# A change to a kernel

A Trainium2 kernel in raw Bass. Each change is traced through the code before it is run; then its result is given, and at the end why.

## The inputs

From the reference program:

~~~python
D_MODEL = 1024
BATCH = 1
SEQ = 256
DEPTH = 2
D_FF = 2816
NORM_EPS = 1e-6
N_BRANCH = 4
GDN_HEADS = 4
GDN_DK = 64
GDN_DV = 64
GDN_CONV = 4
GDN_CHUNK = 64
S5_GROUPS = 16
S5_GROUP_WIDTH = 16
S5_STATE = 64
S5_WIDTH = S5_GROUPS * S5_GROUP_WIDTH
LRU_WIDTH = 256
LRU_BLOCKS = 4
LRU_BLOCK_WIDTH = LRU_WIDTH // LRU_BLOCKS
LRU_CONV = 4
LRU_C = 8.0
RET_HEADS = 4
RET_DK = 64
RET_DV = 64
RET_CHUNK = 128
ROPE_BASE = 10000.0
BRANCH_WIDTH = 256
IN_SPLITS = (
    GDN_HEADS * (2 * GDN_DK + GDN_DV),
    GDN_HEADS * GDN_DV,
    GDN_HEADS,
    GDN_HEADS,
    S5_WIDTH,
    LRU_WIDTH,
    LRU_WIDTH,
    RET_HEADS * RET_DK,
    RET_HEADS * RET_DK,
    RET_HEADS * RET_DV,
    RET_HEADS * RET_DV,
    N_BRANCH * D_MODEL,
)
N_IN = sum(IN_SPLITS)
kernel_name = "hybrid_gdn_s5_rglru_retnet_macaron"
F32 = jnp.float32
~~~

The reference program's inputs, by name, type and shape:

~~~text
x: float32 [1, 256, 1024]
positions: int32 [1, 256]
ffn1_norm: float32 [2, 1024]
ffn1_w_gate: float32 [2, 1024, 2816]
ffn1_w_up: float32 [2, 1024, 2816]
ffn1_w_down: float32 [2, 2816, 1024]
mix_norm: float32 [2, 1024]
w_in: float32 [2, 1024, 6920]
gdn_conv_w: float32 [2, 4, 768]
gdn_a_log: float32 [2, 4]
gdn_dt_bias: float32 [2, 4]
gdn_norm_w: float32 [2, 64]
s5_lambda_re: float32 [2, 16, 64]
s5_lambda_im: float32 [2, 16, 64]
s5_b_re: float32 [2, 16, 64, 16]
s5_b_im: float32 [2, 16, 64, 16]
s5_c_re: float32 [2, 16, 16, 64]
s5_c_im: float32 [2, 16, 16, 64]
s5_d: float32 [2, 16, 16]
s5_log_dt: float32 [2, 16]
s5_w_glu: float32 [2, 256, 256]
s5_b_glu: float32 [2, 256]
lru_conv_w: float32 [2, 4, 256]
lru_conv_b: float32 [2, 256]
lru_w_a: float32 [2, 4, 64, 64]
lru_b_a: float32 [2, 256]
lru_w_i: float32 [2, 4, 64, 64]
lru_b_i: float32 [2, 256]
lru_lambda: float32 [2, 256]
ret_norm_w: float32 [2, 256]
w_branch: float32 [2, 4, 256, 1024]
w_out: float32 [2, 1024, 1024]
ffn2_norm: float32 [2, 1024]
ffn2_w_gate: float32 [2, 1024, 2816]
ffn2_w_up: float32 [2, 1024, 2816]
ffn2_w_down: float32 [2, 2816, 1024]
final_norm: float32 [1024]
~~~

## The kernel

This version passes the check below. Parts that the changes do not touch are left out, as marked.

~~~python
import math
import numpy as np
import concourse.bass as bass
from concourse import mybir
from contextlib import ExitStack
F32 = mybir.dt.float32
F32R = mybir.dt.float32r
ALU = mybir.AluOpType
ACT = mybir.ActivationFunctionType
P = 128
SEQ, DM, DFF, DEPTH = 256, 1024, 2816, 2
KD = DM // P
MF = DFF // P
NB = 4
NH, DH = 4, 64
NCH = SEQ // 64
NST = 8
EPS = 1e-6
RAW_SLOTS = 3
SLOTS = 4
SLOT = 1024
LEVELS = 6
GELU_C = math.sqrt(2.0 / math.pi)
TWO_PI = 2.0 * math.pi
ROUND = 12582912.0
GRID = 384.0
PI_C = [float(np.float32(x)) for x in (6.28125, 0.0019350051879882812, 3.0199159819567e-07)]
PI_SAFE = 3.1415925
SIN_SCALE = 6.283185
PCOLS = {}
_at = 0
for _name, _n in [("n1", 8), ("nm", 8), ("n2", 8), ("gconv", 24), ("dtb", 1), ("alog", 1), ("gnorm", 1),
                  ("lre", 8), ("lim", 8), ("ldt", 8), ("s5d", 2), ("bglu", 2), ("lconv", 8), ("lcb", 2),
                  ("lba", 2), ("lbi", 2), ("lam", 2), ("rnorm", 2), ("sbr", 256), ("sbi", 256),
                  ("scr", 256), ("sci", 256), ("wglu", 512), ("wa", 256), ("wi", 256)]:
    PCOLS[_name] = (_at, _at + _n)
    _at += _n
NPAR = _at
CCOLS = {}
_at = 0
for _name, _n in [("ident", 128), ("one", 1), ("bo", 128), ("incl", 128), ("lev", 128 * LEVELS), ("perm", 128),
                  ("rmask", 4 * 256),
                  ("freq", 1), ("fnorm", 8)]:
    CCOLS[_name] = (_at, _at + _n)
    _at += _n
NCST = _at
PROJ = ["ba", "qkv0", "qkv1", "qkv2", "lx", "ly", "su", "z", "rq", "rk", "rg", "rv"]
SLAB = 53152
DOWN_K = [(0, 8), (8, 15), (15, 22)]
def _pieces():
    out = []
    def pair(name):
        out.extend([(f"{name}.0", 8, None), (f"{name}.1", 8, name)])
    def ffn(f):
        for m in range(MF):
            pair(f"gu{f}_{m}")
        for j in range(4):
            for o in range(2):
                for n, (a, b) in enumerate(DOWN_K):
                    out.append((f"dn{f}_{j}.{3 * o + n}", b - a, f"dn{f}_{j}" if (o, n) == (1, 2) else None))
# ... lines 61 to 74 left out
PIECES = _pieces()
PIECE_INDEX = {name: i for i, (name, _, _) in enumerate(PIECES)}
UNIT_PIECES = {}
for _i, (_name, _, _) in enumerate(PIECES):
    UNIT_PIECES.setdefault(_name.split(".")[0], []).append(_i)
UNIT_ORDER = list(UNIT_PIECES)
PIECE_AT = {}
_at = 0
for _name, _n, _ in PIECES:
    PIECE_AT[_name] = _at
    _at += P * P * _n
LAYER_FLOATS = _at
MAIN = ([("ssq1", "act")] + [(f"gu1_{m}", "dve") for m in range(MF)] + [(f"dn1_{j}", "dve") for j in range(4)]
        + [("ssqm", "act")] + [(n, "act") for n in PROJ] + [(f"g{i}", "act") for i in range(16)]
        + [(f"mg{m}{ab}", "dve") for m in range(KD) for ab in "ab"] + [(f"wo{i}", "dve") for i in range(4)]
        + [("ssq2", "act")] + [(f"gu2_{m}", "dve") for m in range(MF)] + [(f"dn2_{j}", "dve") for j in range(4)])
LEVEL_UNITS = [()] + [("xt", "ty")] * (LEVELS - 2) + [("ty",)]
SIDE = ([("lr", "act"), ("li", "act"), ("l2q", "act"), ("l2k", "act"), ("rowt", "act"), ("ktr", "dve"), ("vtr", "dve"),
         ("eb", "act")]
# ... lines 94 to 105 left out
    def __init__(self, order, banks):
        self.order, self.banks = order, banks
        self.index = {name: i for i, (name, _) in enumerate(order)}
    def bank(self, name):
        return self.banks[self.index[name] % len(self.banks)]
    def ready(self, name):
        return self.index[name] + 1
    def previous(self, name):
        i = self.index[name] - len(self.banks)
        return self.order[i] if i >= 0 else None
    def taken(self, name):
        i = self.index[name]
        return sum(1 for _, e in self.order[:i + 1] if e == self.order[i][1])
def trunk(nc, weights, params, consts, positions, x_in, y_out):
    ctx = ExitStack()
    with ctx:
        base = -(-nc.sbuf_base // 32) * 32
        ctx.enter_context(nc.sbuf_tensor("slab", [P, SLAB + 8], F32))
        place = {"": 0}
        def sb(name, cols, dt=F32, over=None, skip=0):
            if over is None:
                place[name] = place[""]
                place[""] += -(-cols // 8) * 8
                assert place[""] <= SLAB, place[""]
            else:
                place[name] = place[over] + skip
            return nc.alloc_sbuf_tensor_at(name, [P, cols], dt, offset=base + 4 * place[name])
        def two(name, n=2, t=SEQ, dt=F32, over=None, skip=0):
            return sb(name, n * t, dt, over, skip)[:].rearrange("p (k t) -> p k t", k=n)
        x = sb("x", KD * SEQ)[:].rearrange("p (k t) -> p k t", k=KD)
        xh, xl = two("xh", KD, dt=F32R), two("xl", KD, dt=F32R)
        raw = sb("raw", RAW_SLOTS * SLOT)
        whi, wlo = sb("whi", SLOTS * SLOT, F32R), sb("wlo", SLOTS * SLOT, F32R)
# ... lines 139 to 150 left out
        ret = two("ret", 8)
        rq, rk, rg, rv = (ret[:, 2 * i:2 * i + 2, :] for i in range(4))
        flat8 = two("flat8", 8)
# ... lines 154 to 156 left out
        def mats(i):
            return big[:, i * 8 * P:(i + 1) * 8 * P].rearrange("p (h t j c) -> p h t j c", h=2, t=2, j=2)
        dec, attn, low, my, mx, mt = (mats(i) for i in range(6))
# ... lines 160 to 167 left out
        tmpA, tmpB, tmpC, tmpD, tmpE, tmpF = (two("tmp" + c) for c in "ABCDEF")
# ... lines 169 to 178 left out
        psum = [ctx.enter_context(nc.psum_tensor(f"bank{i}", [P, 512], F32)) for i in range(8)]
        main = Units(MAIN, psum[0:4])
        side = Units(SIDE, psum[4:7])
        ybank = psum[7]
        once = {n: nc.alloc_semaphore(n) for n in ("loads", "pre_dve", "pre_act", "pre_pool", "fin_dve", "fin_act",
                                                   "fin_pe", "stored")}
        per_layer = {}
        def S(name):
            if name not in per_layer:
                per_layer[name] = nc.alloc_semaphore(name)
            return per_layer[name]
        def par_(name, a=0, b=None):
            lo, hi = PCOLS[name]
            return par[:, lo + a:(lo + b if b is not None else hi)]
        def cst_(name, a=0, b=None):
            lo, hi = CCOLS[name]
            return cst[:, lo + a:(lo + b if b is not None else hi)]
        def halves(ap, n=2):
            return ap.rearrange("p (k t) -> p k t", k=n)
        def over(ap, n):
            return ap.unsqueeze(1).to_broadcast([P, n, ap.shape[-1]])
# ... lines 200 to 209 left out
        hba, hbi, hbg = small[:, 156:158], small[:, 158:160], small[:, 160:162]
        sp4, ly_, ls_, ls2, lq = (small[:, 162 + 2 * i:164 + 2 * i] for i in range(5))
        def piece_used(i):
            if PIECES[i][2]:
                return S("main"), main.ready(PIECES[i][2])
            return S("part"), sum(1 for _, _, unit in PIECES[:i + 1] if unit is None)
        def slot(ring, i):
            s0 = (i % (RAW_SLOTS if ring is raw else SLOTS)) * SLOT
            return ring[:, s0:s0 + P * PIECES[i][1]]
        def r32(ap):
            return ap.bitcast(F32)
        with nc.Block() as block:
            @block.sync
            def _(sp):
                sp.dma_start(cst[:], consts).then_inc(once["loads"], 16)
                sp.dma_start(ropec.bitcast(mybir.dt.int32), positions).then_inc(once["loads"], 16)
                sp.dma_start(x, x_in).then_inc(once["loads"], 16)
            @block.gpsimd
            def _(pool):
                nc.gpsimd.memset(qkvp[:, :, 0:3], 0.0)
                nc.gpsimd.memset(lxp[:, :, 0:3], 0.0)
                nc.gpsimd.memset(rows, 0.0)
                nc.gpsimd.memset(eps_col, EPS).then_inc(once["pre_pool"], 1)
            @block.vector
            def _(dve):
                n = [0]
                def link(ins):
                    n[0] += 1
                    ins.then_inc(once["pre_dve"], 1)
                    dve.wait_ge(once["pre_dve"], n[0])
                ang, t, r = tmpA[:, 0, :], tmpA[:, 1, :], tmpB[:, 0, :]
                dve.wait_ge(once["loads"], 48)
                link(nc.vector.tensor_copy(ang, ropec.bitcast(mybir.dt.int32)))
                link(nc.vector.tensor_scalar(ang, ang, cst_("freq"), None, ALU.mult))
                for out, quarter in ((tmpC[:, 0, :], 0.0), (tmpC[:, 1, :], 0.25)):
                    link(nc.vector.tensor_scalar(t, ang, 1.0 / TWO_PI, quarter, ALU.mult, ALU.add))
                    link(nc.vector.tensor_scalar(t, t, ROUND, -ROUND, ALU.add, ALU.add))
                    link(nc.vector.scalar_tensor_tensor(r, t, -PI_C[0], ang, ALU.mult, ALU.add))
                    link(nc.vector.scalar_tensor_tensor(r, t, -PI_C[1], r, ALU.mult, ALU.add))
                    link(nc.vector.scalar_tensor_tensor(r, t, -PI_C[2], r, ALU.mult, ALU.add))
                    link(nc.vector.tensor_scalar(r, r, quarter * TWO_PI, PI_SAFE, ALU.add, ALU.min))
                    link(nc.vector.tensor_scalar(out, r, -PI_SAFE, None, ALU.max))
            @block.scalar
            def _(act):
                act.wait_ge(once["pre_dve"], 2 + 2 * 7)
                nc.scalar.activation(ropes, tmpC[:, 0, :], ACT.Sin)
                nc.scalar.activation(ropec, tmpC[:, 1, :], ACT.Sin).then_inc(once["pre_act"], 1)
        with nc.Fori(0, DEPTH) as layer:
            with nc.Block() as block:
                @block.sync
                def _(sp):
                    sp.dma_start(par[:], params[bass.ds(layer, 1), :, :].rearrange("a p n -> (a p) n")).then_inc(S("par"), 16)
                    for i, (name, n, _) in enumerate(PIECES):
                        if i >= RAW_SLOTS:
                            sp.wait_ge(S("low"), i - RAW_SLOTS + 1)
                        at = PIECE_AT[name]
                        src = weights[bass.ds(layer, 1), at:at + P * P * n].rearrange("a (p n) -> (a p) n", p=P)
                        sp.dma_start(slot(raw, i), src).then_inc(S(f"raw{i % RAW_SLOTS}"), 16)
                @block.tensor
                def _(pe):
                    mm = nc.tensor.matmul
                    def piece(name):
                        i = PIECE_INDEX[name]
                        pe.wait_ge(S("low"), i + 1)
                        return [slot(ring, i).rearrange("p (k m) -> p k m", m=P) for ring in (whi, wlo)]
                    def product(out, w, a, start, stop):
                        mm(out, w[0], a[0], start=start, stop=False)
                        mm(out, w[0], a[1], start=False, stop=False)
                        return mm(out, w[1], a[0], start=False, stop=stop)
                    def main_bank(name):
                        if main.previous(name):
                            who = main.previous(name)
                            pe.wait_ge(S(f"main_{who[1]}"), main.taken(who[0]))
                        return main.bank(name)
                    def side_bank(name):
                        if side.previous(name):
                            who = side.previous(name)
                            pe.wait_ge(S(f"side_{who[1]}"), side.taken(who[0]))
                        return side.bank(name)
                    def ssq(unit, which):
                        ps = main_bank(unit)
                        for k in range(KD):
                            if k % 2 == 0:
                                pe.wait_ge(S("squares"), which * 4 + k // 2 + 1)
                            last = mm(ps[:, 0:SEQ], ones, squared[:, k, :], start=(k == 0), stop=(k == KD - 1))
                        last.then_inc(S("main"), 1)
                    def pair(unit, normed=None, merged=False):
                        ps = main_bank(unit)
                        for o in range(len(UNIT_PIECES[unit])):
                            wh, wl = piece(f"{unit}.{o}")
                            for k in range(KD):
                                if normed is not None and o == 0:
                                    pe.wait_ge(S("normed"), normed * KD + k + 1)
                                last = product(ps[:, o * SEQ:(o + 1) * SEQ], (wh[:, k, :], wl[:, k, :]), (xh[:, k, :], xl[:, k, :]),
                                               k == 0, k == KD - 1)
                            if o == 0 and unit != "ba":
                                last.then_inc(S("part"), 1)
                        last.then_inc(S("main"), 1)
                    def ffn(f, which):
                        for m in range(MF):
                            pair(f"gu{f}_{m}", which if m == 0 else None)
                        for j in range(4):
                            unit = f"dn{f}_{j}"
                            ps = main_bank(unit)
                            for o in range(2):
                                for n, (k0, k1) in enumerate(DOWN_K):
                                    wh, wl = piece(f"{unit}.{3 * o + n}")
                                    for m in range(k0, k1):
                                        if j == 0 and o == 0:
                                            pe.wait_ge(S("hidden"), MF * (f - 1) + m + 1)
                                        last = product(ps[:, o * SEQ:(o + 1) * SEQ], (wh[:, m - k0, :], wl[:, m - k0, :]),
                                                       (hh[:, m, :], hl[:, m, :]), m == 0, m == MF - 1)
                                    if (o, n) != (1, 2):
                                        last.then_inc(S("part"), 1)
                            last.then_inc(S("main"), 1)
# ... lines 325 to 331 left out
                    for o in range(2):
                        wh, wl = piece(f"rv.{o}")
                        for j in range(2):
                            c, q = slice(j * P, (j + 1) * P), j * SEQ + o * P
                            for k in range(KD):
                                last = product(ps[:, q:q + P], (xh[:, k, c], xl[:, k, c]), (wh[:, k, :], wl[:, k, :]), k == 0, k == KD - 1)
                        last.then_inc(S("main" if o else "part"), 1)
                    def gate(i):
                        pair(f"g{i}")
# ... lines 341 to 375 left out
                    def over_all(unit, row, hp):
                        ps = side_bank(unit)
                        for t in range(2):
                            h = 2 * t + hp
                            last = mm(ps[:, t * SEQ:(t + 1) * SEQ], ident[:, row + h:row + h + 1].to_broadcast([P, P]), rows, start=True, stop=True)
                        last.then_inc(S("side"), 1)
                    def against_k(unit, q0, hp):
                        ps = side_bank(unit)
                        r = slice(64 * hp, 64 * hp + 64)
                        for t in range(2):
                            for j in range(2):
                                c = slice(j * P, (j + 1) * P)
                                o = (t * 2 + j) * P
                                last = mm(ps[:, o:o + P], qkv[r, 2 + t, c], qkv[r, q0 + t, c], start=True, stop=True)
                        last.then_inc(S("side"), 1)
# ... lines 391 to 400 left out
                    def s5_in(s):
                        ps = side_bank(f"pq{s}")
                        r, c = slice(32 * (s % 4), 32 * (s % 4) + 32), (s // 4) * P
                        mm(ps[:, 0:SEQ], par_("sbr", c, c + P)[r], su[r, s // 4, :], start=True, stop=True)
                        mm(ps[:, SEQ:512], par_("sbi", c, c + P)[r], su[r, s // 4, :], start=True, stop=True).then_inc(S("side"), 1)
                    def s5_out(s):
                        pe.wait_ge(S("s5x"), s + 1)
                        q = 32 * (s % 4)
                        o = ybank[q:q + 32, (s // 4) * SEQ:(s // 4 + 1) * SEQ]
                        xs = (tmpE, tmpF)[s % 2]
                        mm(o, par_("scr", s * 32, s * 32 + 32), xs[:, 0, :], start=True, stop=False, tile_position=(0, q))
                        mm(o, par_("sci", s * 32, s * 32 + 32), xs[:, 1, :], start=False, stop=True, tile_position=(0, q)).then_inc(S("s5y"), 1)
# ... lines 413 to 471 left out
                    def state_up(n):
                        j, r = n // 2, slice(64 * (n % 2), 64 * (n % 2) + 64)
                        if n == 0:
                            pe.wait_ge(S("side_act"), side.taken("u"))
                        else:
                            pe.wait_ge(S("side_dve"), side.taken(f"ws{n}"))
                        ps = side_bank(f"su{n}")
                        for t in range(2):
                            last = mm(ps[:, t * P:(t + 1) * P], kdec[r, j, t * P:(t + 1) * P], uu[r, j, t * P:(t + 1) * P], start=True, stop=True)
                        last.then_inc(S("side"), 1)
# ... lines 482 to 494 left out
                    def scores(h):
                        t, r = h // 2, slice(64 * (h % 2), 64 * (h % 2) + 64)
                        ps = side_bank(f"sc{h}")
                        mm(ps[:, 0:SEQ], rk[r, t, 0:P], rq[r, t, :], start=True, stop=True)
                        mm(ps[:, SEQ:384], rk[r, t, P:SEQ], rq[r, t, P:SEQ], start=True, stop=True).then_inc(S("side"), 1)
# ... lines 500 to 555 left out
                                n = 2 * ab + n2
                                for k in range(2):
                                    last = product(ps[:, n2 * SEQ:(n2 + 1) * SEQ], (wh[:, 2 * n + k, :], wl[:, 2 * n + k, :]),
                                                   (brh[:, n, k, :], brl[n][:, k, :]), k == 0, k == 1)
                            last.then_inc(S("main"), 1)
                    for i in range(4):
                        pair(f"wo{i}", normed=2 if i == 0 else None)
                    ssq("ssq2", 2)
                    ffn(2, 3)
                @block.scalar
                def _(act):
                    A = nc.scalar.activation
                    chain = [0]
                    def link(ins):
                        chain[0] += 1
                        ins.then_inc(S("act"), 1)
                        act.wait_ge(S("act"), chain[0])
                    split = [0]
                    def split_to(n):
                        for i in range(split[0], min(n, len(PIECES))):
                            act.wait_ge(S(f"raw{i % RAW_SLOTS}"), 16 * (i // RAW_SLOTS + 1))
                            if i >= SLOTS:
                                act.wait_ge(*piece_used(i - SLOTS))
                            A(slot(whi, i), slot(raw, i), ACT.Copy).then_inc(S("high"), 1)
                        split[0] = max(split[0], n)
                    def ahead(unit):
                        split_to(UNIT_PIECES[unit][-1] + 3)
                    def square(which, j):
                        if which:
                            act.wait_ge(S("main_dve"), main.taken((f"dn1_{j}", f"wo{j}")[which - 1]))
                        A(squared[:, 2 * j:2 * j + 2, :], x[:, 2 * j:2 * j + 2, :], ACT.Square).then_inc(S("squares"), 1)
                    def high_inputs(which):
                        src = ret if which == 2 else flat8
                        for k in range(KD):
                            if which == 2:
                                ahead(f"mg{k}")
                            act.wait_ge(S("xf"), which * KD + k + 1)
                            A(xh[:, k, :], src[:, k, :], ACT.Copy).then_inc(S("xh"), 1)
                    def rms(unit, which):
                        act.wait_ge(S("main"), main.ready(unit))
                        A(tmpA[:, 0, :], main.bank(unit)[:, 0:SEQ], ACT.Sqrt, bias=eps_col, scale=1.0 / DM).then_inc(S("main_act"), 1)
                        high_inputs(which)
                    def high_hidden(f, m):
                        act.wait_ge(S("main_dve"), main.taken(f"gu{f}_{m}"))
                        A(hh[:, m, :], tmpC[:, m % 2, :], ACT.Copy).then_inc(S("hh"), 1)
                    def silus(f, ms):
                        for m in ms:
                            ahead(f"gu{f}_{m}")
                            act.wait_ge(S("main"), main.ready(f"gu{f}_{m}"))
                            if m >= 2:
                                act.wait_ge(S("main_dve"), main.taken(f"gu{f}_{m - 2}"))
                            A(tmpB[:, m % 2, :], main.bank(f"gu{f}_{m}")[:, 0:SEQ], ACT.Silu).then_inc(S(f"silu{f}"), 1)
                            if m:
                                high_hidden(f, m - 1)
                        if m == MF - 1:
                            high_hidden(f, m)
# ... lines 612 to 638 left out
                    act.wait_ge(S("main"), main.ready("ba"))
                    A(tmpB[:, 0, :], main.bank("ba")[:, 0:SEQ], ACT.Identity, bias=par_("dtb")).then_inc(S("main_act"), 1)
                    act.wait_ge(S("main_act"), main.taken("ba"))
                    link(A(tmpF[:, 0, :], tmpB[:, 0, :], ACT.Abs))
# ... lines 643 to 670 left out
                    def gate(i):
                        ahead(f"g{i}")
                        act.wait_ge(S("main"), main.ready(f"g{i}"))
                        if i == 11:
                            act.wait_ge(S("s5x"), 8)
                        if i == 15:
                            act.wait_ge(S("branch2"), 1)
                        A(gates[:, 2 * i:2 * i + 2, :], halves(main.bank(f"g{i}")[:]), ACT.Tanh, scale=0.5).then_inc(S("main_act"), 1)
# ... lines 679 to 696 left out
                    act.wait_ge(S("gelu_in"), 1)
                    A(tmpD, tmpD, ACT.Tanh, scale=GELU_C).then_inc(S("gelu_t"), 1)
                    act.wait_ge(S("side"), side.ready("eb"))
                    A(egb, halves(side.bank("eb")[:]), ACT.Exp).then_inc(S("side_act"), 1)
# ... lines 701 to 706 left out
                    for lv in range(LEVELS):
                        for hp in range(2):
                            act.wait_ge(S("side"), side.ready(f"t{hp}_{lv}"))
                            A(flat(mt if lv else mx)[:, hp, :], side.bank(f"t{hp}_{lv}")[:], ACT.Identity).then_inc(S("side_act"), 1)
                        gate(5 + lv)
                    act.wait_ge(S("side"), side.ready("u"))
# ... lines 713 to 716 left out
                    def inter(n):
                        act.wait_ge(S("side"), side.ready(f"oi{n}"))
                        A(go[:, :, 64 * n:64 * n + 64], halves(side.bank(f"oi{n}")[:, 0:P]), ACT.Identity).then_inc(S("side_act"), 1)
                    gate(12)
                    inter(1)
                    act.wait_ge(S("rotated"), 2)
                    A(tmpA, rg, ACT.Tanh, scale=0.5).then_inc(S("rgt"), 1)
                    gate(13)
                    inter(2)
                    act.wait_ge(S("side"), side.ready("ro"))
                    A(tmpB, halves(side.bank("ro")[:]), ACT.Identity).then_inc(S("side_act"), 1)
                    gate(14)
                    inter(3)
                    act.wait_ge(S("side_dve"), side.taken("rm"))
                    A(tmpC, tmpB, ACT.Square).then_inc(S("ro_sq"), 1)
                    gate(15)
                    act.wait_ge(S("side_dve"), side.taken("oa1"))
                    A(tmpD, go, ACT.Square).then_inc(S("go_sq"), 1)
                    act.wait_ge(S("side"), side.ready("rv2"))
                    A(tmpC, halves(side.bank("rv2")[:]), ACT.Sqrt, bias=eps_col).then_inc(S("side_act"), 1)
                    act.wait_ge(S("side"), side.ready("gs"))
                    A(tmpD, halves(side.bank("gs")[:]), ACT.Sqrt, bias=eps_col).then_inc(S("side_act"), 1)
                    act.wait_ge(S("s5gin"), 1)
                    A(tmpE, tmpE, ACT.Tanh, scale=GELU_C).then_inc(S("s5gt"), 1)
                    act.wait_ge(S("side"), side.ready("glu"))
                    A(tmpF[:, 0, :], side.bank("glu")[:, 0:SEQ], ACT.Tanh, scale=0.25, bias=hbg[:, 0:1])
                    A(tmpF[:, 1, :], side.bank("glu")[:, SEQ:512], ACT.Tanh, scale=0.25, bias=hbg[:, 1:2]).then_inc(S("side_act"), 1)
                    high_inputs(2)
                    for i in range(4):
                        ahead(f"wo{i}")
                        square(2, i)
                    rms("ssq2", 3)
                    silus(2, range(MF))
                    for j in range(4):
                        ahead(f"dn2_{j}")
                @block.gpsimd
                def _(pool):
                    tt = nc.gpsimd.tensor_tensor
                    def level_blocks(lv):
                        for hp in range(2):
                            if lv == 0:
                                pool.wait_ge(S("side_dve"), side.taken(f"qk{hp}"))
                            elif lv == 1:
                                pool.wait_ge(S("y_first"), hp + 1)
                            else:
                                pool.wait_ge(S("side"), side.ready(f"t{hp}_{lv - 1}"))
                            tt(lowc[:, hp].rearrange("p t j c -> p (t j) c"), low[:, hp].rearrange("p t j c -> p (t j) c"),
                               over(cst_("lev", lv * P, (lv + 1) * P), 4), ALU.mult).then_inc(S("lowc"), 1)
                    def s5_back(s):
                        ss, xs = (tmpC, tmpD)[s % 2], (tmpE, tmpF)[s % 2]
                        pool.wait_ge(S("s5s"), s + 1)
                        if s >= 1:
                            pool.wait_ge(S("s5x"), s)
                        if s >= 2:
                            pool.wait_ge(S("s5y"), s - 1)
                        tt(xs, ss, over(cosE[:, s, :], 2), ALU.mult)
                        tt(s5n, ss, over(sinE[:, s, :], 2), ALU.mult).then_inc(S("pool"), 1)
                        pool.wait_ge(S("pool"), s + 1)
                        tt(xs[:, 0, :], xs[:, 0, :], s5n[:, 1, :], ALU.subtract)
                        tt(xs[:, 1, :], xs[:, 1, :], s5n[:, 0, :], ALU.add).then_inc(S("s5x"), 1)
                    ts = nc.gpsimd.tensor_scalar
                    ta, tb, tok = turns_a, turns_b, over(tmpF[:, 0, :], 8)
                    chain = [0]
                    def link(ins):
                        chain[0] += 1
                        ins.then_inc(S("turn_step"), 1)
                        pool.wait_ge(S("turn_step"), chain[0])
                    pool.wait_ge(S("normed"), KD)
                    pool.wait_ge(S("pang"), 1)
                    pool.wait_ge(S("tokens"), 1)
                    link(tt(ta, tok, sm["t1"].unsqueeze(2).to_broadcast([P, 8, SEQ]), ALU.mult))
                    link(ts(tb, ta, ROUND, -ROUND, ALU.add, ALU.add))
                    link(tt(ta, ta, tb, ALU.subtract))
                    link(tt(tb, tok, sm["phl"].unsqueeze(2).to_broadcast([P, 8, SEQ]), ALU.mult))
                    link(tt(tb, ta, tb, ALU.add))
                    link(ts(ta, tb, ROUND, -ROUND, ALU.add, ALU.add))
                    tt(ta, tb, ta, ALU.subtract).then_inc(S("turns"), 1)
                    pool.wait_ge(S("turns"), 1)
                    link(ts(tb, tb, 0.25, None, ALU.add))
                    pool.wait_ge(S("tables"), 1)
                    link(ts(ta, tb, ROUND, -ROUND, ALU.add, ALU.add))
                    tt(tb, tb, ta, ALU.subtract).then_inc(S("turns"), 1)
                    level_blocks(0)
                    for hp in range(2):
                        pool.wait_ge(S("lowc"), hp + 1)
                        tt(my[:, hp].rearrange("p t j c -> p (t j) c"), over(ident, 4), lowc[:, hp].rearrange("p t j c -> p (t j) c"),
                           ALU.subtract).then_inc(S("y_first"), 1)
                    for lv in range(LEVELS):
                        if lv + 1 < LEVELS:
                            level_blocks(lv + 1)
                        if lv + 2 == LEVELS:
                            pool.wait_ge(S("lowc"), 2 * LEVELS)
                            nc.gpsimd.memset(state, 0.0).then_inc(S("state_zero"), 1)
                        if lv < 4:
                            s5_back(2 * lv)
                            s5_back(2 * lv + 1)
                @block.vector
                def _(dve):
                    V = nc.vector
                    chain = [0]
                    def link(ins):
                        chain[0] += 1
                        ins.then_inc(S("dve"), 1)
                        dve.wait_ge(S("dve"), chain[0])
                    split = [0]
                    def split_to(n):
                        for i in range(split[0], min(n, len(PIECES))):
                            dve.wait_ge(S("high"), i + 1)
                            V.tensor_tensor(slot(wlo, i), slot(raw, i), r32(slot(whi, i)), ALU.subtract).then_inc(S("low"), 1)
                        split[0] = max(split[0], n)
                    def ahead(unit):
                        split_to(UNIT_PIECES[unit][-1] + 3)
                    def low_input(which, k):
                        src = ret if which == 2 else flat8
                        dve.wait_ge(S("xh"), which * KD + k + 1)
                        V.tensor_tensor(xl[:, k, :], src[:, k, :], r32(xh[:, k, :]), ALU.subtract).then_inc(S("normed"), 1)
                    def normed(unit, which, wname):
                        dve.wait_ge(S("main_act"), main.taken(unit))
                        link(V.reciprocal(tmpA[:, 1, :], tmpA[:, 0, :]))
                        for k in range(KD):
                            V.scalar_tensor_tensor(flat8[:, k, :], x[:, k, :], par_(wname, k, k + 1), tmpA[:, 1, :], ALU.mult, ALU.mult).then_inc(S("xf"), 1)
                            if k:
                                low_input(which, k - 1)
                        low_input(which, KD - 1)
                    def low_hidden(f, m):
                        dve.wait_ge(S("hh"), MF * (f - 1) + m + 1)
                        V.tensor_tensor(hl[:, m, :], tmpC[:, m % 2, :], r32(hh[:, m, :]), ALU.subtract).then_inc(S("hidden"), 1)
                    def up(f, ms):
                        for m in ms:
                            ahead(f"gu{f}_{m}")
                            dve.wait_ge(S(f"silu{f}"), m + 1)
                            if m >= 2:
                                dve.wait_ge(S("hidden"), MF * (f - 1) + m - 1)
                            ps = main.bank(f"gu{f}_{m}")
                            V.tensor_tensor(tmpC[:, m % 2, :], tmpB[:, m % 2, :], ps[:, SEQ:512], ALU.mult).then_inc(S("main_dve"), 1)
                            if m:
                                low_hidden(f, m - 1)
                        if m == MF - 1:
                            low_hidden(f, m)
                    def down(units, scale):
                        for j, unit in enumerate(units):
                            ahead(unit)
                            dve.wait_ge(S("main"), main.ready(unit))
                            V.scalar_tensor_tensor(x[:, 2 * j:2 * j + 2, :], halves(main.bank(unit)[:]), scale, x[:, 2 * j:2 * j + 2, :],
                                                   ALU.mult, ALU.add).then_inc(S("main_dve"), 1)
                    split_to(2)
                    dve.wait_ge(S("par"), 16)
# ... lines 864 to 877 left out
                    link(V.tensor_scalar(sm["t1"], sm["ph"], GRID, -GRID, ALU.add, ALU.add))
                    V.tensor_tensor(sm["phl"], sm["ph"], sm["t1"], ALU.subtract).then_inc(S("pang"), 1)
                    dve.wait_ge(S("pang"), 1)
                    up(1, range(0, 3))
# ... lines 882 to 1017 left out
                    def cols(r, j):
                        return rowT[:, j, 32 * r:32 * r + 4].unsqueeze(2).to_broadcast([P, 4, DH])
                    def heads(ap):
                        return ap.rearrange("p (h d) -> p h d", h=4)
# ... lines 1022 to 1034 left out
                    def branch(n, src):
                        link(V.tensor_copy(brh[:, n], src))
                        V.tensor_tensor(brl[n], src, r32(brh[:, n]), ALU.subtract).then_inc(S(f"branch{n}"), 1)
# ... lines 1038 to 1115 left out
                    def values(n):
                        r, j = slice(64 * (n % 2), 64 * (n % 2) + 64), n // 2
                        dve.wait_ge(S("side"), side.ready(f"ws{n}"))
                        V.tensor_tensor(uu[r, j, :], uu[r, j, :], side.bank(f"ws{n}")[r, 0:256], ALU.subtract).then_inc(S("side_dve"), 1)
                    def masked(h):
                        dve.wait_ge(S("side"), side.ready(f"sc{h}"))
                        mask = cst_("rmask", SEQ * h, SEQ * (h + 1))
                        V.tensor_tensor(scm[:, h, 0:SEQ], side.bank(f"sc{h}")[:, 0:SEQ], mask, ALU.mult)
                        V.tensor_tensor(scm[:, h, SEQ:384], side.bank(f"sc{h}")[:, SEQ:384], mask[:, 0:P], ALU.mult).then_inc(S("side_dve"), 1)
# ... lines 1125 to 1148 left out
                    dve.wait_ge(S("side"), side.ready("rm"))
                    V.tensor_tensor(tmpB, tmpB, halves(side.bank("rm")[:]), ALU.subtract).then_inc(S("side_dve"), 1)
                    ahead("g15")
                    dve.wait_ge(S("side_act"), side.taken("oi3"))
# ... lines 1153 to 1174 left out
                    dve.wait_ge(S("side_act"), side.taken("glu"))
                    link(V.scalar_tensor_tensor(tmpF, tmpF, 1.0, tmpE, ALU.add, ALU.mult))
                    link(V.tensor_scalar(tmpF, tmpF, 0.25, None, ALU.mult))
                    branch(1, tmpF)
                    gbr = gates.rearrange("p (n m) t -> p n m t", n=NB)
                    dve.wait_ge(S("main_act"), main.taken("g15"))
                    for m in range(KD):
                        ahead(f"mg{m}")
                        for ab, t in enumerate((tmpA, tmpB)):
                            unit = f"mg{m}{'ab'[ab]}"
                            dve.wait_ge(S("main"), main.ready(unit))
                            V.scalar_tensor_tensor(t, gbr[:, 2 * ab:2 * ab + 2, m, :], 1.0, halves(main.bank(unit)[:]), ALU.add, ALU.mult).then_inc(S("main_dve"), 1)
                        dve.wait_ge(S("main_dve"), main.taken(f"mg{m}b"))
                        link(V.tensor_tensor(tmpA, tmpA, tmpB, ALU.add))
                        V.tensor_tensor(ret[:, m, :], tmpA[:, 0, :], tmpA[:, 1, :], ALU.add).then_inc(S("xf"), 1)
                        if m:
                            low_input(2, m - 1)
                        dve.wait_ge(S("xf"), 2 * KD + m + 1)
                    low_input(2, KD - 1)
                    down([f"wo{i}" for i in range(4)], 0.5)
                    normed("ssq2", 3, "n2")
                    up(2, range(MF))
                    down([f"dn2_{j}" for j in range(4)], 0.5)
            handles = [per_layer[n].num for n in per_layer]
            assert sorted(handles) == list(range(min(handles), max(handles) + 1))
            nc.all_engine_barrier(sems_to_clear=range(min(handles), max(handles) + 1))
        with nc.Block() as block:
            @block.scalar
            def _(act):
                nc.scalar.activation(flat8, x, ACT.Square).then_inc(once["fin_act"], 1)
                act.wait_ge(once["fin_pe"], 1)
                nc.scalar.activation(tmpA[:, 0, :], psum[0][:, 0:SEQ], ACT.Sqrt, bias=eps_col, scale=1.0 / DM).then_inc(once["fin_act"], 1)
            @block.tensor
            def _(pe):
                pe.wait_ge(once["fin_act"], 1)
                for k in range(KD):
                    last = nc.tensor.matmul(psum[0][:, 0:SEQ], ones, flat8[:, k, :], start=(k == 0), stop=(k == KD - 1))
                last.then_inc(once["fin_pe"], 1)
            @block.vector
            def _(dve):
                dve.wait_ge(once["fin_act"], 2)
                nc.vector.reciprocal(tmpA[:, 1, :], tmpA[:, 0, :]).then_inc(once["fin_dve"], 1)
                dve.wait_ge(once["fin_dve"], 1)
                for k in range(KD):
                    nc.vector.scalar_tensor_tensor(ret[:, k, :], x[:, k, :], cst_("fnorm", k, k + 1), tmpA[:, 1, :], ALU.mult, ALU.mult).then_inc(once["fin_dve"], 1)
            @block.sync
            def _(sp):
                for j in range(2):
                    sp.wait_ge(once["fin_dve"], 1 + 4 * (j + 1))
                    sp.dma_start(y_out[:, 4 * j:4 * j + 4, :], ret[:, 4 * j:4 * j + 4, :]).then_inc(once["stored"], 16)
                sp.wait_ge(once["stored"], 32)
def _weight_stream(a, l):
    def tiles(w):
        k, m = w.shape
        return w.reshape(k // P, P, m // P, P).transpose(1, 2, 0, 3)
    out = {}
    def pair(name, w):
        for o in range(w.shape[1]):
            out[f"{name}.{o}"] = w[:, o]
# ... lines 1234 to 1256 left out
    wo = tiles(a["w_out"][l])
# ... lines 1258 to 1264 left out
    def put(name, v):
        lo, hi = PCOLS[name]
        p[:, lo:hi] = v.reshape(P, hi - lo)
# ... lines 1268 to 1307 left out
    def put(name, v):
        lo, hi = CCOLS[name]
        c[:, lo:hi] = np.asarray(v, np.float64).reshape(P, hi - lo)
# ... lines 1311 to 1337 left out
def kernel(**inputs):
# ... lines 1339 to 1350 left out
    args = [nc.dram_tensor(n, v.shape, _mybir.dt.from_np(v.dtype), kind="ExternalInput").ap() for n, v in arrays.items()]
    args.append(nc.dram_tensor("y_out", (P, KD, SEQ), F32, kind="ExternalOutput").ap())
# ... lines 1353 to 1356 left out
~~~

## The check

Each version is built for the chip and then run in the instruction-level simulator with its race detector on. The run must end, and the outputs must be finite and agree with the reference within bounds. A version can fail by a data race, a semaphore race, a deadlock, NaN or inf, wrong values, a read of memory that it has not written, or a refusal by the build. The simulator fills memory that was never written with NaN and refuses most reads of bytes that still belong to an earlier tile.

## Change 1, to the kernel above

~~~diff
--- before.py
+++ after.py
@@ -84,6 +84,9 @@
     PIECE_AT[_name] = _at
     _at += P * P * _n
 LAYER_FLOATS = _at
+BY_POOL = [i for i, (_n, _, _) in enumerate(PIECES)
+           if _n.startswith("mg") or (_n.split(".")[0] in PROJ[1:] + ["g0", "g1", "g2", "g3"] and _n.endswith(".1"))]
+BY_DVE = [i for i in range(len(PIECES)) if i not in BY_POOL]
 MAIN = ([("ssq1", "act")] + [(f"gu1_{m}", "dve") for m in range(MF)] + [(f"dn1_{j}", "dve") for j in range(4)]
         + [("ssqm", "act")] + [(n, "act") for n in PROJ] + [(f"g{i}", "act") for i in range(16)]
         + [(f"mg{m}{ab}", "dve") for m in range(KD) for ab in "ab"] + [(f"wo{i}", "dve") for i in range(4)]
@@ -213,6 +216,9 @@
             if PIECES[i][2]:
                 return S("main"), main.ready(PIECES[i][2])
             return S("part"), sum(1 for _, _, unit in PIECES[:i + 1] if unit is None)
+        def low_ready(i):
+            name, mine = ("low_pool", BY_POOL) if i in BY_POOL else ("low_dve", BY_DVE)
+            return S(name), mine.index(i) + 1
         def slot(ring, i):
             s0 = (i % (RAW_SLOTS if ring is raw else SLOTS)) * SLOT
             return ring[:, s0:s0 + P * PIECES[i][1]]
@@ -261,7 +267,7 @@
                     sp.dma_start(par[:], params[bass.ds(layer, 1), :, :].rearrange("a p n -> (a p) n")).then_inc(S("par"), 16)
                     for i, (name, n, _) in enumerate(PIECES):
                         if i >= RAW_SLOTS:
-                            sp.wait_ge(S("low"), i - RAW_SLOTS + 1)
+                            sp.wait_ge(*low_ready(i - RAW_SLOTS))
                         at = PIECE_AT[name]
                         src = weights[bass.ds(layer, 1), at:at + P * P * n].rearrange("a (p n) -> (a p) n", p=P)
                         sp.dma_start(slot(raw, i), src).then_inc(S(f"raw{i % RAW_SLOTS}"), 16)
@@ -270,7 +276,7 @@
                     mm = nc.tensor.matmul
                     def piece(name):
                         i = PIECE_INDEX[name]
-                        pe.wait_ge(S("low"), i + 1)
+                        pe.wait_ge(*low_ready(i))
                         return [slot(ring, i).rearrange("p (k m) -> p k m", m=P) for ring in (whi, wlo)]
                     def product(out, w, a, start, stop):
                         mm(out, w[0], a[0], start=start, stop=False)
@@ -300,6 +306,8 @@
                             for k in range(KD):
                                 if normed is not None and o == 0:
                                     pe.wait_ge(S("normed"), normed * KD + k + 1)
+                                if merged and o == 0:
+                                    pe.wait_ge(S("merged"), k + 1)
                                 last = product(ps[:, o * SEQ:(o + 1) * SEQ], (wh[:, k, :], wl[:, k, :]), (xh[:, k, :], xl[:, k, :]),
                                                k == 0, k == KD - 1)
                             if o == 0 and unit != "ba":
@@ -559,9 +567,9 @@
                                                    (brh[:, n, k, :], brl[n][:, k, :]), k == 0, k == 1)
                             last.then_inc(S("main"), 1)
                     for i in range(4):
-                        pair(f"wo{i}", normed=2 if i == 0 else None)
+                        pair(f"wo{i}", merged=i == 0)
                     ssq("ssq2", 2)
-                    ffn(2, 3)
+                    ffn(2, 2)
                 @block.scalar
                 def _(act):
                     A = nc.scalar.activation
@@ -585,12 +593,14 @@
                             act.wait_ge(S("main_dve"), main.taken((f"dn1_{j}", f"wo{j}")[which - 1]))
                         A(squared[:, 2 * j:2 * j + 2, :], x[:, 2 * j:2 * j + 2, :], ACT.Square).then_inc(S("squares"), 1)
                     def high_inputs(which):
-                        src = ret if which == 2 else flat8
                         for k in range(KD):
-                            if which == 2:
-                                ahead(f"mg{k}")
                             act.wait_ge(S("xf"), which * KD + k + 1)
-                            A(xh[:, k, :], src[:, k, :], ACT.Copy).then_inc(S("xh"), 1)
+                            A(xh[:, k, :], flat8[:, k, :], ACT.Copy).then_inc(S("xh"), 1)
+                    def high_merged():
+                        for k in range(KD):
+                            split_to(UNIT_PIECES[f"mg{k}"][-1] + 4)
+                            act.wait_ge(S("summed"), k + 1)
+                            A(xh[:, k, :], ret[:, k, :], ACT.Copy).then_inc(S("sum_high"), 1)
                     def rms(unit, which):
                         act.wait_ge(S("main"), main.ready(unit))
                         A(tmpA[:, 0, :], main.bank(unit)[:, 0:SEQ], ACT.Sqrt, bias=eps_col, scale=1.0 / DM).then_inc(S("main_act"), 1)
@@ -741,17 +751,21 @@
                     act.wait_ge(S("side"), side.ready("glu"))
                     A(tmpF[:, 0, :], side.bank("glu")[:, 0:SEQ], ACT.Tanh, scale=0.25, bias=hbg[:, 0:1])
                     A(tmpF[:, 1, :], side.bank("glu")[:, SEQ:512], ACT.Tanh, scale=0.25, bias=hbg[:, 1:2]).then_inc(S("side_act"), 1)
-                    high_inputs(2)
+                    high_merged()
                     for i in range(4):
                         ahead(f"wo{i}")
                         square(2, i)
-                    rms("ssq2", 3)
+                    rms("ssq2", 2)
                     silus(2, range(MF))
                     for j in range(4):
                         ahead(f"dn2_{j}")
                 @block.gpsimd
                 def _(pool):
                     tt = nc.gpsimd.tensor_tensor
+                    def low_parts(names):
+                        for i in [i for i in BY_POOL if PIECES[i][0].split(".")[0] in names]:
+                            pool.wait_ge(S("high"), i + 1)
+                            tt(slot(wlo, i), slot(raw, i), r32(slot(whi, i)), ALU.subtract).then_inc(S("low_pool"), 1)
                     def level_blocks(lv):
                         for hp in range(2):
                             if lv == 0:
@@ -796,6 +810,7 @@
                     pool.wait_ge(S("tables"), 1)
                     link(ts(ta, tb, ROUND, -ROUND, ALU.add, ALU.add))
                     tt(tb, tb, ta, ALU.subtract).then_inc(S("turns"), 1)
+                    low_parts(PROJ + [f"g{i}" for i in range(4)])
                     level_blocks(0)
                     for hp in range(2):
                         pool.wait_ge(S("lowc"), hp + 1)
@@ -810,6 +825,12 @@
                         if lv < 4:
                             s5_back(2 * lv)
                             s5_back(2 * lv + 1)
+                    for m in range(KD + 1):
+                        if m < KD:
+                            low_parts([f"mg{m}"])
+                        if m:
+                            pool.wait_ge(S("sum_high"), m)
+                            tt(xl[:, m - 1, :], ret[:, m - 1, :], r32(xh[:, m - 1, :]), ALU.subtract).then_inc(S("merged"), 1)
                 @block.vector
                 def _(dve):
                     V = nc.vector
@@ -820,16 +841,15 @@
                         dve.wait_ge(S("dve"), chain[0])
                     split = [0]
                     def split_to(n):
-                        for i in range(split[0], min(n, len(PIECES))):
+                        for i in [i for i in BY_DVE if split[0] <= i < n]:
                             dve.wait_ge(S("high"), i + 1)
-                            V.tensor_tensor(slot(wlo, i), slot(raw, i), r32(slot(whi, i)), ALU.subtract).then_inc(S("low"), 1)
+                            V.tensor_tensor(slot(wlo, i), slot(raw, i), r32(slot(whi, i)), ALU.subtract).then_inc(S("low_dve"), 1)
                         split[0] = max(split[0], n)
                     def ahead(unit):
                         split_to(UNIT_PIECES[unit][-1] + 3)
                     def low_input(which, k):
-                        src = ret if which == 2 else flat8
                         dve.wait_ge(S("xh"), which * KD + k + 1)
-                        V.tensor_tensor(xl[:, k, :], src[:, k, :], r32(xh[:, k, :]), ALU.subtract).then_inc(S("normed"), 1)
+                        V.tensor_tensor(xl[:, k, :], flat8[:, k, :], r32(xh[:, k, :]), ALU.subtract).then_inc(S("normed"), 1)
                     def normed(unit, which, wname):
                         dve.wait_ge(S("main_act"), main.taken(unit))
                         link(V.reciprocal(tmpA[:, 1, :], tmpA[:, 0, :]))
@@ -1178,21 +1198,25 @@
                     branch(1, tmpF)
                     gbr = gates.rearrange("p (n m) t -> p n m t", n=NB)
                     dve.wait_ge(S("main_act"), main.taken("g15"))
+                    def merge_sum(m):
+                        a, b = ((tmpA, tmpB), (tmpC, tmpD))[m % 2]
+                        dve.wait_ge(S("main_dve"), main.taken(f"mg{m}b"))
+                        link(V.tensor_tensor(a, a, b, ALU.add))
+                        V.tensor_tensor(ret[:, m, :], a[:, 0, :], a[:, 1, :], ALU.add).then_inc(S("summed"), 1)
                     for m in range(KD):
                         ahead(f"mg{m}")
-                        for ab, t in enumerate((tmpA, tmpB)):
+                        pair_ab = ((tmpA, tmpB), (tmpC, tmpD))[m % 2]
+                        if m >= 2:
+                            dve.wait_ge(S("summed"), m - 1)
+                        for ab, t in enumerate(pair_ab):
                             unit = f"mg{m}{'ab'[ab]}"
                             dve.wait_ge(S("main"), main.ready(unit))
                             V.scalar_tensor_tensor(t, gbr[:, 2 * ab:2 * ab + 2, m, :], 1.0, halves(main.bank(unit)[:]), ALU.add, ALU.mult).then_inc(S("main_dve"), 1)
-                        dve.wait_ge(S("main_dve"), main.taken(f"mg{m}b"))
-                        link(V.tensor_tensor(tmpA, tmpA, tmpB, ALU.add))
-                        V.tensor_tensor(ret[:, m, :], tmpA[:, 0, :], tmpA[:, 1, :], ALU.add).then_inc(S("xf"), 1)
                         if m:
-                            low_input(2, m - 1)
-                        dve.wait_ge(S("xf"), 2 * KD + m + 1)
-                    low_input(2, KD - 1)
+                            merge_sum(m - 1)
+                    merge_sum(KD - 1)
                     down([f"wo{i}" for i in range(4)], 0.5)
-                    normed("ssq2", 3, "n2")
+                    normed("ssq2", 2, "n2")
                     up(2, range(MF))
                     down([f"dn2_{j}" for j in range(4)], 0.5)
             handles = [per_layer[n].num for n in per_layer]
~~~

### Trace

1. The diff, hunk by hunk.
   - `BY_POOL` and `BY_DVE` partition piece indices: every `mg`, plus the `.1` pieces of PROJ[1:] and g0 to g3, go to the pool engine; the rest stay on the vector engine.
   - `low_ready(i)` replaces `S("low")` with `low_pool` or `low_dve`, used by sync (raw ring) and by PE in `piece`.
   - `pair` gains a `merged` wait for wo0. `ffn(2, 2)`, `rms("ssq2", 2)` and `normed("ssq2", 2, ...)` renumber the third norm.
   - `high_merged` replaces `high_inputs(2)` on scalar, with semaphores `summed` and `sum_high` and a `+ 4` look-ahead.
   - Pool gains `low_parts` after the turns and an mg loop at the end, writing `wlo` and `xl`.
   - Vector's `split_to` skips pool pieces; the merge alternates (tmpA, tmpB) with (tmpC, tmpD), and `merge_sum` runs one trip late.

2. Raw ring, 3 slots. Piece i's DMA waits `low_ready(i - RAW_SLOTS)`. Is the count right with two counters? Each engine handles its list in ascending order: `for i in [i for i in BY_DVE if split[0] <= i < n]`, and `low_parts` filters `BY_POOL` in order. So `mine.index(i) + 1` is reached only when low i is complete. Low i had waited `S("high"), i + 1`, so scalar's read of the slot had ended too. Overwriting is ordered.

3. whi/wlo ring, 4 slots. Could pool write `wlo` slot i while PE reads i-4? Scalar waits `piece_used(i - SLOTS)` before high i, and pool waits high i+1, which carries that order across. PE waits the counter of the engine that wrote the piece. Each counter has one incrementing engine, so no mixed wait arises.

4. Does the first `low_parts` call cover its list and nothing of mg? Its names are PROJ plus g0 to g3, and `BY_POOL` keeps only `.1` pieces there. `ba` is excluded by `PROJ[1:]`. The list runs from qkv0.1 to g3.1; mg0 to mg7 are taken in the last loop. Every pool piece is taken once.

5. Can pool stall at `low_parts` for ever? It stands after `turns`, `pang`, `tokens` and `tables`, and before `level_blocks(0)`. The last piece, g3.1, needs its high, which scalar issues by `ahead("g2")` (last index + 2 is g3.1). The raw of g3.1 needs low of g2.0, on vector; high g3.1 needs g1.1 used by PE. Later pool signals to other engines, before the last mg loop, are `lowc`, `y_first`, `s5x` and `state_zero`. On scalar, the printed level loop waits `t{hp}_{lv}` and then runs `gate(5 + lv)`, so gates 0 to 4 belong before it in unit order. The first printed `s5x` wait on scalar is at gate 11. The exact PE and vector orders around g0 to g3, and the producers of `tokens` and `tables`, are in omitted lines. Nothing printed closes a cycle.

6. The mg phase: one piece of 8 tiles per m is implied by `wh[:, 2 * n + k, :]`. First trip: `ahead("g15")` gives high of mg0 and mg1. Pool low mg0 and PE mg0 follow; vector issues both products for m=0 into tmpA and tmpB and makes no sum. Trip 1: pool low mg1 precedes its wait `sum_high >= 1`; PE mg1 runs; vector writes tmpC and tmpD, then `merge_sum(0)` raises summed to 1. Scalar k=0 had highs to mg3 to issue first: mg3's raw needs low mg0, and its slot needs g15.1 used. Both are already possible, so sum_high becomes 1.

7. Middle trip m=5. Pool low mg5 needs sum_high 4 from trip 4, hence summed 4 from `merge_sum(3)` in vector trip 4. High mg5 came at scalar k=2. Vector trip 5 then has mg5 and runs `merge_sum(4)`. No cycle.

8. Last trips. Vector m=6 calls `ahead("mg6")`, waiting high of wo0.0 (mg7+1). Scalar issues it at k=5, after summed 5 from vector trip 5; its raw needs low mg5 and its slot needs mg4 used. Both hold. At m=7, wo0.1 (mg7+2) is issued at k=6 after summed 6 from trip 6; raw needs low mg6, slot needs mg5. At k=7, wo1.0 needs low mg7 and mg6 used. Pool's m=8 trip takes sum_high 8. The chain ends.

9. Would the old `+ 3` count have mattered? Vector's trip 6 needs wo0.0 while its sum for 6 is still pending, and `+ 4` supplies it at k=5, a trip earlier. The late sum is matched.

10. Merge temporaries. Trip m waits `S("summed"), m - 1` for m >= 2; `merge_sum(m-2)` is increment m-1, so its reads of that pair have completed. Inside `merge_sum`, the `main_dve` wait covers both products, and `link` orders the add before the second read, which the vector page of the Trainium skill makes necessary even on one engine.

11. tmpC and tmpD are new in this phase. Their printed earlier accesses are scalar's Square and Sqrt, PE's reads for rv2 and gs (ended before the Sqrt, by `side.ready`), and pool's `s5_back`, long finished by `s5x`. Scalar raised `side_act` for gs before glu, and vector waits `side.taken("glu")`. Whether some `brl` tile overlays them is in omitted lines.

12. xh and xl. Scalar's xh[:, 0] waits summed 1, which follows PE's mg1 and hence g15's reads of xh and xl. Pool writes xl[:, k] after sum_high k+1, and ret[:, k] is ready through summed. PE wo0 waits `merged` k+1 for each k, and xh is covered transitively. Merged reaches 8.

13. Third norm: `normed`, `xf` and `xh` receive 8 each from ssq1 and ssqm, then 8 more; which=2 gives 17 to 24 in all three users, `ffn(2, 2)` included. Vector's later xl writes wait xh 17 and follow PE's wo products, since ssq2 follows wo on PE.

14. Legality: pool's new operands are SBUF only (`raw`, `whi`, `wlo`, `ret`, `xh`, `xl`), full 128 partitions, elementwise. The GPSIMD page of the Trainium skill bars only PSUM here. The float32r output takes the same form as vector's; no printed line forbids it. New semaphores are allocated through `S`, so the final clear includes them.

15. Weighing. No certain fault was found. The riskiest new access is pool's `wlo` write, closed by `pool.wait_ge(S("high"), i + 1)`. The remaining doubt is a wait cycle through omitted lines at `low_parts` before `level_blocks(0)`, then an overlay on tmpC or tmpD. A pass is the forecast.

Verdict before the run: it passes the check (chance of passing: 77 in 100).

### Result

The version passed the check.

## Why change 1 passed

A near version deadlocked:

~~~text
DeadlockException: Deadlock detected!
simulate(): machine quiescent with 11 timeline(s) still parked — deadlock:
  Core 0: ACT waits for DVE, DVE waits for ACT.
  The program has branches, so an instruction said to be still to come may never run.
  Core 0: ACT is stuck at I-7910 (Activation, kernel.py:603): summed (Sem171) is 5 and must be >= 6. DVE I-9344 (TensorTensor, kernel.py:1205) adds 1 on each pass of its loop, and DVE is stuck in that loop at I-9382; 7 more instructions would add to it.
[cut]
~~~

From that version to this one:

~~~diff
--- before.py
+++ after.py
@@ -599,5 +599,5 @@
                     def high_merged():
                         for k in range(KD):
-                            ahead(f"mg{k}")
+                            split_to(UNIT_PIECES[f"mg{k}"][-1] + 4)
                             act.wait_ge(S("summed"), k + 1)
                             A(xh[:, k, :], ret[:, k, :], ACT.Copy).then_inc(S("sum_high"), 1)
~~~

The place most easily broken is the end of the merge, where the vector engine's one-trip-late sum meets scalar's look-ahead over `wo0.0`, the second piece after mg6. In trip 6 vector runs `ahead("mg6")`, which covers pieces up to mg6+2. The mg pieces now belong to pool, so in the earlier merge trips this call waits on none of them. In trip 6 it meets `wo0.0`, a vector piece, and waits on its `high`. Only afterwards does the same trip run `merge_sum(5)`, which raises `summed` to 6.

In this version scalar at k=5 runs `split_to(UNIT_PIECES[f"mg{k}"][-1] + 4)`, which reaches mg5+3, that is `wo0.0`, before it waits `summed` 6. The raw and ring slots it needs depend on low mg5 and the use of mg4, both available by then.

The near version's `ahead(f"mg{k}")` stops at mg5+2, that is mg7, so the high of `wo0.0` comes only at k=6, after `summed` 6. The message shows this state: ACT I-7910 has `summed` 5 and must have 6, and DVE waits for ACT. I-9382 is likely the wait in `ahead("mg6")`; the cut message does not print it. The rule comes from the code: a blocking wait must not precede, on its engine, the increment that its producer awaits.

On a chip. No chip run of this version is shown, and a pass in the simulator leaves that open.

The trace in hindsight. The forecast was right. Step 8 decided it: `wo0.0` is issued at k=5 after `summed` 5, and the later pairs k=6 with `wo0.1` and k=7 with `wo1.0` recount correctly. Step 9 saw the edge of the near fault but left its consequence unstated: the sum that blocks is `merge_sum(5)`, the increment to 6. No step's conclusion is false, but step 11's list of the printed earlier accesses is incomplete: it leaves out the feed-forward uses of `tmpC` and scalar's `A(tmpD, tmpD, ACT.Tanh, scale=GELU_C)`, both earlier in the layer. Step 5 rested on left-out lines for the order around g0 to g3 and the producers of `tokens` and `tables`; step 6 inferred one piece per mg; step 11 left a possible overlay on tmpC or tmpD open. The pass settles the first and last doubts for the simulator.

To carry over. When a consumer is delayed by one loop trip, recount the producer's look-ahead at the last trips, where pieces change owner: check that each piece the consumer waits on is issued before the producer waits for the delayed result.
